# A change to a kernel

A Trainium2 kernel in raw Bass. Each change is traced through the code before it is run; then its result is given, and at the end why.

## The inputs

From the reference program:

~~~python
D_MODEL = 1024
BATCH = 1
SEQ = 128
DEPTH = 2
DEC_BATCH = 1
DEC_SEQ = 512
PAST_LEN = 128
GRID_W = 64
N_EVEN = (DEPTH + 1) // 2
N_ODD = DEPTH // 2
N_MOD = 6
RMS_EPS = 1e-6
ROPE_THETA = 10000.0
NEG_INF = -1e30
Q_BLOCK = 128
CONV_DIM = 512
CONV_W = 3
HEAD_DIM_B = 64
N_HEADS_B = 8
N_KV_B = 2
WINDOW = 128
BAND_BLOCK = 128
EVEN_IN = 3 * CONV_DIM + (N_HEADS_B + 2 * N_KV_B) * HEAD_DIM_B
EVEN_OUT = CONV_DIM + N_HEADS_B * HEAD_DIM_B
N_HEADS_C = 8
Q_LORA = 384
KV_LORA = 256
NOPE_C = 64
ROPE_C = 32
V_DIM_C = 64
MLA_SCALE = (NOPE_C + ROPE_C) ** -0.5
CHUNK = 128
N_GROUPS_D = 4
GROUP_DIM_D = 128
D_D = N_GROUPS_D * GROUP_DIM_D
ODD_IN = Q_LORA + KV_LORA + ROPE_C + 2 * D_D
ODD_OUT = N_HEADS_C * V_DIM_C + D_D
PEER_HEADS = 8
PEER_DK = 256
N_KEYS = 128
N_EXPERTS = N_KEYS * N_KEYS
PEER_TOPK = 16
PEER_BLOCK = 128
kernel_name = "hybrid_diffusion_prefix_step"
~~~

The reference program's inputs, by name, type and shape:

~~~text
x_prompt: float32 [1, 128, 1024]
x_sample: float32 [1, 512, 1024]
cache_attn_k: float32 [1, 1, 128, 2, 64]
cache_attn_v: float32 [1, 1, 128, 2, 64]
cache_mla_ckv: float32 [1, 1, 128, 256]
cache_mla_krope: float32 [1, 1, 128, 32]
c: float32 [1, 1024]
c_ctx: float32 [1024]
w_mod: float32 [2, 1024, 6144]
b_mod: float32 [2, 6144]
g_norm1: float32 [2, 1024]
g_norm2: float32 [2, 1024]
ev_w_in: float32 [1, 1024, 2304]
ev_conv_w: float32 [1, 3, 512]
ev_sink: float32 [1, 8]
ev_w_out: float32 [1, 1024, 1024]
od_w_in: float32 [1, 1024, 1696]
od_g_qnorm: float32 [1, 384]
od_w_uq: float32 [1, 384, 768]
od_g_kvnorm: float32 [1, 256]
od_w_ukv: float32 [1, 256, 1024]
od_g_sgu: float32 [1, 512]
od_w_spatial: float32 [1, 4, 128, 128]
od_b_spatial: float32 [1, 4, 128]
od_w_out: float32 [1, 1024, 1024]
peer_wq: float32 [2, 1024, 2048]
peer_subkeys: float32 [2, 8, 2, 128, 128]
peer_u: float32 [2, 16384, 1024]
peer_v: float32 [2, 16384, 1024]
g_final: float32 [1024]
~~~

## The kernel

This version passes the check below. Parts that the changes do not touch are left out, as marked.

~~~python
import concourse.bass as bass
from concourse import mybir
from contextlib import ExitStack
P = 128
D, KD = 1024, 8
NP_TOK, NL_TOK = 128, 512
T, NT = 640, 5
HALF = 320
NKEY, PICKS = 128, 128
NH = 8
EPS = 1e-6
SCALE_B, SCALE_C = 64.0 ** -0.5, 96.0 ** -0.5
SPLIT, FOUND = 8, 8
GROUP = 4
NEG = -1.0e30
def plan():
    chunks, products = [], []
    def add(layer, kind, n, made=1, size=1024, together=False):
        first = len(products)
        for i in range(n):
            if not together:
                first = len(products)
            if not together or i == n - 1:
                products.extend([(layer, kind, i, j, len(chunks)) for j in range(made)])
            chunks.append((layer, kind, i, size, first, first + made))
    add(0, "in", 18)
    add(0, "out", 8)
    add(0, "wq", 16)
    add(0, "u", 128)
    add(0, "v", 128, made=0)
    add(1, "dzv", 4, made=3, together=True)
    add(1, "in", 10)
    add(1, "ukv_v", 1, made=3)
    add(1, "head", 8, made=2, size=3 * 96 + 2 * 128)
    add(1, "out", 8)
    add(1, "wq", 16)
    add(1, "u", 128)
    add(1, "v", 128, made=0)
    return chunks, products
CHUNKS, PRODUCTS = plan()
def slots():
    slot, before, loads, had = [], [], [], {}
    start = {l: next(n for n, c in enumerate(CHUNKS) if c[:2] == (l, "u")) for l in range(2)}
    for n, chunk in enumerate(CHUNKS):
        w = (n - start[chunk[0]]) % SPLIT
        last, count = had.get(w, (None, 0))
        slot.append(w)
        before.append(last)
        loads.append(count + 1)
        had[w] = n, count + 1
    return slot, before, loads
SLOT, BEFORE, LOADS = slots()
def chunk_at(layer, kind):
    return next(n for n, c in enumerate(CHUNKS) if c[0] == layer and c[1] == kind)
def product_at(layer, kind):
    return next(n for n, c in enumerate(PRODUCTS) if c[0] == layer and c[1] == kind)
def build(nc, a):
    F, R, U32, BF = mybir.dt.float32, mybir.dt.float32r, mybir.dt.uint32, mybir.dt.bfloat16
    ALU, ACT, AX = mybir.AluOpType, mybir.ActivationFunctionType, mybir.AxisListType
    ctx = ExitStack()
    with ctx:
        slab_bytes = 212 * 1024 - 4480
        slab = ctx.enter_context(nc.sbuf_tensor("slab", [P, slab_bytes // 4], F))
        base = nc.sbuf_base - slab_bytes
        end = [base]
        def at(name, shape, off, dt=F):
            return nc.alloc_sbuf_tensor_at(name, shape, dt, offset=off)
        def sb(name, shape, dt=F):
            size = 4
            for n in shape[1:]:
                size *= n
            if dt == BF:
                size //= 2
            off = end[0]
            end[0] += (size + 31) // 32 * 32
            return at(name, shape, off, dt)
        def sem(name):
            return ctx.enter_context(nc.semaphore(name))
        SPOTS = NKEY * P * NL_TOK
        BY_DVE = 10
        FIRST_MOD = 16
        x = sb("x", [P, KD, T])
        act_at = end[0]
        a_hi = sb("a_hi", [P, KD, T], R)
        a_lo = sb("a_lo", [P, KD, T], R)
        w_hi = sb("w_hi", [P, SPLIT, 1024], R)
        w_in = sb("w_in", [P, SPLIT, 1024])
        w_lo = at("w_lo", [P, SPLIT, 1024], end[0] - SPLIT * 4096, R)
        ident = sb("ident", [P, P])
        ones = sb("ones", [P, P])
        iota = sb("iota", [P, P])
        iota_b = sb("iota_b", [P, P], BF)
        mask_at = end[0]
        mask = sb("mask", [P, 384])
        perm = sb("perm", [P, P])
        rope_at = end[0]
        rope = sb("rope", [P, 2, NL_TOK])
        mod = sb("mod", [P, 2, 48, 2])
        b_mod = sb("b_mod", [P, 2, 48])
        g_norm = sb("g_norm", [P, 5, KD])
        gain = sb("gain", [P, 4, KD, 2])
        mod_v = sb("mod_v", [P, 3, 2])
        sink = sb("sink", [P, NH])
        conv_w = sb("conv_w", [P, 4, 3])
        g_small = sb("g_small", [P, 5])
        stat = sb("stat", [P, 4, 8])
        ss = sb("ss", [P, 8])
        c_cols = sb("c_cols", [P, KD, 2])
        tok = sb("tok", [P, 1])
        tokens, asides = sb("tokens", [P, NT - 1]), sb("asides", [P, NT - 1])
        tmp_at = end[0]
        tmp = sb("tmp", [P, 2, T])
        rstd = sb("rstd", [P, T])
        picks = at("picks", [P, 3, NT, PICKS], tmp_at)
        a_out_at = end[0]
        a_out = sb("a_out", [P, 2, T])
        work = end[0]
        room = base + slab_bytes - work
        assert room >= 62464, room
        y = at("y", [P, KD, T], work)
        kT = at("kT", [P, 768], work + 20480)
        vt = at("vt", [P, 6, P], work + 23552)
        u_pad = at("u_pad", [P, 648], work + 26624)
        gate_c = at("gate_c", [P, T], work + 29216)
        conv = at("conv", [P, 642], work + 31776)
        s_sb = at("s_sb", [P, 4, 512], work + 36416)
        pt_sb = at("pt_sb", [P, 2, 512], work + 44608)
        vv = at("vv", [P, NT, 512], work + 20480)
        vt1 = at("vt1", [P, 6, 512], work + 20480)
        cq = at("cq", [P, 3, T], work + 32768)
        ckv = at("ckv", [P, 2, T], work + 40448)
        ckv_old = at("ckv_old", [P, 2, P], work + 45568)
        kr = at("kr", [32, T], work + 46592)
        kr_rope = at("kr_rope", [32, 2, NL_TOK], work + 49152)
        p_sb = at("p_sb", [P, 2, T], work + 46592)
        pt1 = at("pt1", [P, T], work + 51712)
        ws_t = at("ws_t", [P, 4, P], work)
        b_s = at("b_s", [1, 4, P], work + 2048)
        g_sgu = at("g_sgu", [P, 512], work + 4096)
        cq_hi = at("cq_hi", [P, 3, T], act_at, R)
        cq_lo = at("cq_lo", [P, 3, T], act_at + 7680, R)
        ckv_hi = at("ckv_hi", [P, 2, 768], act_at + 15360, R)
        ckv_lo = at("ckv_lo", [P, 2, 768], act_at + 21504, R)
        k_head = at("k_head", [96, 2, 768], act_at + 27648)
        q_head = at("q_head", [96, 2, T], act_at + 33792)
        c_all = at("c_all", [P, 2, D], work + 54272)
        w_mod = at("w_mod", [P, BY_DVE, D], act_at)
        w_mod0 = at("w_mod0", [P, FIRST_MOD - BY_DVE, D], work)
        w_mod_b = at("w_mod_b", [P, 2, D], work + 36416)
        w_mod_d = [at(f"w_mod_d{i}", [P, D], (work + 49152, tmp_at)[i]) for i in range(2)]
        w_mod_c = at("w_mod_c", [P, 3, D], work + 20480)
        w_mod_v = [at(f"w_mod_v{i}", [P, D], act_at + 32768 + 4096 * i) for i in range(2)]
        w_mod_u = at("w_mod_u", [P, 4, D], work + 16384)
        unread_u = at("unread_u", [P, 2, D], work + 32768)
        unread = at("unread", [P, D], a_out_at)
        scores = at("scores", [P, NT, 16, NKEY], work)
        subk = at("subk", [P, 16, NKEY], work + 40960)
        cand = at("cand", [P, NH, 16, 16], work + 40960)
        top_v = at("top_v", [P, 16, 16], work + 49152)
        top_i = at("top_i", [P, 16, 16], work + 50176, U32)
        top_f = at("top_f", [P, 16, 16], work + 51200)
        best = at("best", [P, NH, 16], work + 52224)
        place = at("place", [P, NH, 16], work + 52736, U32)
        part_i = at("part_i", [P, NH, 16], work + 53248, U32)
        part_f = at("part_f", [P, NH, 16], work + 53760)
        gate_v = at("gate_v", [P, NT - 1, PICKS], work + 8192)
        spot_i = at("spot_i", [P, NT - 1, PICKS], work + 10240, U32)
        spot, repeated = at("spot", [P, PICKS], work + 49152), at("repeated", [P, PICKS], work + 49664)
        aside, some = at("aside", [P, PICKS], work + 50176), at("some", [P, PICKS], work + 50688)
        same = at("same", [P, 16 * 112], work + 40960)
        zeros = [at(f"zeros{l}", [P, NL_TOK], work + (34368, 54272)[l]) for l in range(2)]
        ag = at("ag", [P, 4, 2, NL_TOK], work)
        p_his = at("p_his", [P, SPLIT, NL_TOK], act_at, R)
        p_los = at("p_los", [P, SPLIT, NL_TOK], act_at + 16384, R)
        found = at("found", [P, FOUND, D], work + 16384)
        total = at("total", [P, D], a_out_at)
        unread_v = at("unread_v", [P, D], tmp_at)
        where = at("where", [P, 2, PICKS], work + 45056)
        where_i = at("where_i", [P, 2, PICKS], rope_at, U32)
        pick_act = at("pick_act", [P, PICKS], rope_at + 1024)
        part_now = at("part_now", [P, 8], rope_at + 1536)
        p_out = [at("p_out0", [P, 512], mask_at), at("p_out1", [P, 512], rope_at + 2048)]
        l_out = [at(f"l_out{i}", [P, NL_TOK], a_out_at + 2048 * i) for i in range(2)]
        gate_d = [nc.dram_tensor(f"gate_d{l}", (SPOTS + NL_TOK * PICKS, 1), F, kind="Internal").ap() for l in range(2)]
        gate_rows = [t[0:SPOTS].rearrange("(c p t) o -> c p (t o)", c=NKEY, p=P) for t in gate_d]
        act_p = [nc.dram_tensor(f"act_p{l}", (NKEY * P * NP_TOK, 1), F, kind="Internal").ap() for l in range(2)]
        act_p_rows = [t.rearrange("(t e) o -> t (e o)", t=NP_TOK) for t in act_p]
        acc = [ctx.enter_context(nc.psum_tensor(f"acc{i}", [P, 2, 512], F)) for i in range(2)]
        aux = [ctx.enter_context(nc.psum_tensor(f"aux{i}", [P, 2, 512], F)) for i in range(2)]
        const_in = sem("const_in")
        const1_in, cache_in, cache1_in = sem("const1_in"), sem("cache_in"), sem("cache1_in")
        raw_in = [sem(f"raw_in{i}") for i in range(SPLIT)]
        hi_done, lo_done, slot_ready = sem("hi_done"), sem("lo_done"), sem("slot_ready")
        made = sem("made")
        taken = [sem(f"taken{i}") for i in range(2)]
        mod_in = [sem(f"mod_in{i}") for i in range(FIRST_MOD)]
        mod_b_in = [sem(f"mod_b_in{i}") for i in range(2)]
        mod_d_in = [sem(f"mod_d_in{i}") for i in range(2)]
        mod_c_in = [sem(f"mod_c_in{i}") for i in range(3)]
        x_in, ones_in, c_cols_in, c_ready = sem("x_in"), sem("ones_in"), sem("c_cols_in"), sem("c_ready")
        mod_pe_used = sem("mod_pe_used")
        mod_used, silu_ready = sem("mod_used"), sem("silu_ready")
        mod_v_in = [sem(f"mod_v_in{i}") for i in range(2)]
        mod_u_in, mod_u_used = [sem(f"mod_u_in{i}") for i in range(4)], sem("mod_u_used")
        mod_v_used, mod_v_sum, c_in = sem("mod_v_used"), sem("mod_v_sum"), sem("c_in")
        dve_step, modulated = sem("dve_step"), sem("modulated")
        sq_ready, sq_used = sem("sq_ready"), sem("sq_used")
        var_ready, rstd_ready = sem("var_ready"), sem("rstd_ready")
        h_ready, hi_ready, lo_ready = sem("h_ready"), sem("hi_ready"), sem("lo_ready")
        rope_done, rope_applied = sem("rope_done"), sem("rope_applied")
        s_done, s_read = sem("s_done"), sem("s_read")
        neg_ready, e_ready, p_ready = sem("neg_ready"), sem("e_ready"), sem("p_ready")
        pt_done, pt_ready, pv_done, pv_read = sem("pt_done"), sem("pt_ready"), sem("pv_done"), sem("pv_read")
        state_out = sem("state_out")
        mix_done, mix_read, vv_ready = sem("mix_done"), sem("mix_read"), sem("vv_ready")
        conv_ready, ss_ready, ss_inv, ss_root = sem("conv_ready"), sem("ss_ready"), sem("ss_inv"), sem("ss_root")
        lat_norm, lat_hi, lat_lo, kr_ready = sem("lat_norm"), sem("lat_hi"), sem("lat_lo"), sem("kr_ready")
        sc_done, sc_read = sem("sc_done"), sem("sc_read")
        subk_in = sem("subk_in")
        shifted, exp_done, picks_ready = sem("shifted"), sem("exp_done"), sem("picks_ready")
        zero_ready, zero_out = sem("zero_ready"), [sem(f"zero_out{l}") for l in range(2)]
        spots_ready, spots_out = sem("spots_ready"), [sem(f"spots_out{t}") for t in range(NT - 1)]
        a_st = [sem(f"a_stored{i}") for i in range(2)]
        ag_in = [sem(f"ag_in{i}") for i in range(4)]
        p_made, p_hi, p_lo = sem("p_made"), sem("p_hi"), sem("p_lo")
        v_done, v_taken, v_sum = sem("v_done"), sem("v_taken"), sem("v_sum")
        hi_v, lo_v, where_ready = sem("hi_v"), sem("lo_v"), sem("where_ready")
        found_in = [sem(f"found_in{i}") for i in range(FOUND)]
        act_in = [sem(f"act_in{i}") for i in range(2)]
        made_p, taken_p = sem("made_p"), sem("taken_p")
        p_st = [sem(f"p_stored{i}") for i in range(2)]
        part_ready, added, total_turned = sem("part_ready"), sem("added"), sem("total_turned")
        y_ready, y_out = sem("y_ready"), sem("y_out")
        block = ctx.enter_context(nc.Block())
        N_CONST, N_CONST1 = 10, 5
        MODS_U = 16
        MODS_AT = 14 * SPLIT
        MODS_LATE = 8
        MODS_B, MODS_D, MODS_C = range(16, 26), range(26, 32), range(32, 40)
        B_BESIDE, D_BESIDE = range(1, 6), (8, 9, 11, 12, 14, 16)
        C_BESIDE = {25: (0, 5), 26: (5, 6), 27: (6, 7), 28: (7, 8)}
        D_AT = (4, 10, 12, 19, 21, 28)
        LATE = SPLIT
        SPLIT_BOTH = NKEY - LATE + NKEY
        ROUTED = (1, 2, 3, 4, 0)
        EXP_AT = (12, 32, 56, 80, 104)
        ZEROS = 16
        OUT = {l: product_at(l, "out") for l in range(2)}
        WQ = {l: product_at(l, "wq") for l in range(2)}
        UM = {l: product_at(l, "u") for l in range(2)}
        IN = {l: product_at(l, "in") for l in range(2)}
        DZV = product_at(1, "dzv")
        UKV, HEAD = product_at(1, "ukv_v"), product_at(1, "head")
        UC = {l: chunk_at(l, "u") for l in range(2)}
        VC = {l: chunk_at(l, "v") for l in range(2)}
        A_ALL = (NKEY // 2, NKEY // 2)
        BODIES = NKEY // SPLIT
        NUNIT = NT * NH
        OCTETS = PICKS // 8
        FOURS = NKEY // GROUP
        V_BANKS = [(b, h) for b in ("aux1", "aux0", "acc0", "acc1") for h in range(2)]
        ADDS = [("latent", k) for k in range(4)] + [("prompt", k) for k in range(4)] + \
               [(side, k) for k in range(4, KD) for side in ("latent", "prompt")]
        SQ = [0, 8, 16, 24, 27, 29, 37]
        CONV_FIRST, CONV_EVERY = 2, 3
        MIXED_AT = [34, 35, 36, 37, 38, 39, 40]
        UNITS0 = [(j, s, b) for j in range(4) for s in range(2) for b in range(NT)]
        def local(b):
            lo, hi = max(1, b - 1), min(4, b + 1)
            return lo + 1, hi - lo + 1
        def key_tiles(b):
            return [1] if b == 0 else [0] + [local(b)[0] + c for c in range(local(b)[1])]
        def s_bank(u):
            return aux[0][:, u % 2, :]
        def conv_done(v):
            c = CONV_FIRST + v // CONV_EVERY
            return c if v >= 0 and v % CONV_EVERY == CONV_EVERY - 1 and c < 12 else None
        def keys_of(b):
            return P if b == 0 else P + local(b)[1] * P
        def halves(t):
            return t.rearrange("p (h t) -> p h t", h=2)
        def wait(eng, s, value):
            if not isinstance(value, int) or value > 0:
                eng.wait_ge(s, value)
        def has_taken(eng, m):
            eng.wait_ge(taken[m % 2], m // 2 + 1)
        def split_by_pool(n):
            return n + 1 - SPLIT_BOTH * CHUNKS[n][0]
        def input_by_both(l, c):
            return SPLIT_BOTH * l + c - LATE + 1
        def value_by_both(l, c):
            return SPLIT_BOTH * l + NKEY - LATE + c + 1
        def last_use(n):
            layer, kind, i, size, first, past = CHUNKS[n]
            if kind == "v":
                return v_done, NKEY * layer + i + 1
            if kind == "u":
                return made_p, NKEY // GROUP * layer + i // GROUP + 1
            return made, past
        def v_bank(dt):
            name, h = V_BANKS[dt]
            return {"aux1": aux[1], "aux0": aux[0], "acc0": acc[0], "acc1": acc[1]}[name][:, h, :]
        def landing(slot, size=1024):
            return w_in[:, slot, 0:size]
        def source(n):
            layer, kind, i, size = CHUNKS[n][:4]
            if kind in ("u", "v"):
                return a[kind][layer, i]
            if kind == "wq":
                return a["wq"][layer, i]
            if kind == "head":
                return a["head"][i]
            if kind == "dzv":
                return a["in1"][i]
            if kind == "in" and layer == 1:
                return a["in1"][4 + i]
            if kind == "ukv_v":
                return a["ukv_v"]
            return a[f"{kind}{layer}"][i]
        @block.sync
        def _(sp):
            def load_chunk(n):
                if BEFORE[n] is not None:
                    sp.wait_ge(*last_use(BEFORE[n]))
                sp.dma_start(landing(SLOT[n], CHUNKS[n][3]), source(n)).then_inc(raw_in[SLOT[n]], 16)
            for n in range(2):
                load_chunk(n)
            for n in range(BY_DVE):
                if n < FIRST_MOD - BY_DVE:
                    sp.dma_start(w_mod0[:, n], a["w_mod0"][n]).then_inc(mod_in[BY_DVE + n], 16)
                sp.dma_start(w_mod[:, n], a["w_mod"][0, n]).then_inc(mod_in[n], 16)
            def used(tile):
                return tile + 1 - (FIRST_MOD - BY_DVE)
            for l in range(2):
                for n in range(0 if l else 1, len(CHUNKS)):
                    if CHUNKS[n][0] == l and CHUNKS[n][1] not in ("u", "v"):
                        if n >= 2:
                            load_chunk(n)
                        if l == 0 and n in B_BESIDE:
                            for k in MODS_B[2 * (n - 1):2 * n]:
                                if n > 1:
                                    sp.wait_ge(mod_used, used(k - 2))
                                sp.dma_start(w_mod_b[:, k % 2], a["w_mod"][0, k]).then_inc(mod_b_in[k % 2], 16)
                        if l == 0 and n in D_BESIDE:
                            i = D_BESIDE.index(n)
                            if i == 0:
                                sp.wait_ge(lo_ready, KD)
                            if i >= 2:
                                sp.wait_ge(mod_used, used(MODS_D[i - 2]))
                            sp.dma_start(w_mod_d[i % 2][:], a["w_mod"][0, MODS_D[i]]).then_inc(mod_d_in[i % 2], 16)
                        if l == 0 and n in C_BESIDE:
                            for i in range(*C_BESIDE[n]):
                                if i == 0:
                                    sp.wait_ge(pv_done, NUNIT)
                                    sp.wait_ge(conv_ready, 4)
                                    sp.wait_ge(state_out, 32)
                                if i >= 3:
                                    sp.wait_ge(mod_used, used(MODS_C[i - 3]))
                                sp.dma_start(w_mod_c[:, i % 3], a["w_mod"][0, MODS_C[i]]).then_inc(mod_c_in[i % 3], 16)
                def load_inputs(i, u):
                    if isinstance(i, int) and i == 0:
                        sp.wait_ge(*last_use(BEFORE[UC[l] + u]))
                    else:
                        sp.wait_ge(made_p, FOURS * l + u // GROUP - 1 + 2 * i)
                    sp.dma_start(landing(u), a["u"][l, bass.ds(u + SPLIT * i, 1)].rearrange("o p n -> (o p) n"))\
                      .then_inc(raw_in[u], 16)
                def load_modulation(t):
                    if t >= 4:
                        sp.wait_ge(mod_u_used, t - 3)
                    rows = a["w_mod"][0, 40 + t] if t < MODS_LATE else a["w_mod"][1, t - MODS_LATE]
                    sp.dma_start(w_mod_u[:, t % 4, :], rows).then_inc(mod_u_in[t % 4], 16)
                for u in range(SPLIT):
                    load_inputs(0, u)
                with sp.Fori(1, MODS_AT // SPLIT if l == 0 else BODIES) as i:
                    for u in range(SPLIT):
                        load_inputs(i, u)
                if l == 0:
                    sp.wait_ge(shifted, NT)
                    for t in range(4):
                        load_modulation(t)
                    for c in range(MODS_AT, NKEY):
                        load_inputs(c // SPLIT, c % SPLIT)
                        load_modulation(c - MODS_AT + 4)
                    for t in range(NKEY - MODS_AT + 4, MODS_LATE + MODS_U):
                        load_modulation(t)
                def load_values(c, u):
                    slot = u
                    sp.dma_start(landing(slot), a["v"][l, bass.ds(c, 1)].rearrange("o p n -> (o p) n"))\
                      .then_inc(raw_in[slot], 16)
                def load_ag(c, u):
                    if not (isinstance(c, int) and c < 4):
                        sp.wait_ge(p_lo, NKEY * l + c - 3)
                    for w, rows in enumerate((a["act_s"][l, bass.ds(c, 1), :, P:T], gate_rows[l][bass.ds(c, 1)])):
                        sp.dma_start(ag[:, u % 4, w], rows.rearrange("o p n -> (o p) n")).then_inc(ag_in[u % 4], 16)
                for u in range(GROUP):
                    sp.wait_ge(*last_use(BEFORE[VC[l] + u]))
                    load_values(u, u)
                for t in range(NT - 1):
                    sp.wait_ge(spots_out[t], 16 * PICKS * (l + 1))
                for s in range(2):
                    sp.wait_ge(a_st[s], 16 * (A_ALL[s] * l + SPLIT // 2))
                for u in range(GROUP):
                    load_ag(u, u)
                for u in range(GROUP, SPLIT):
                    sp.wait_ge(*last_use(BEFORE[VC[l] + u]))
                    load_values(u, u)
                for s in range(2):
                    sp.wait_ge(a_st[s], 16 * A_ALL[s] * (l + 1))
                if l == 0:
                    for u in range(2):
                        sp.dma_start(w_mod_v[u][:], a["w_mod"][1, MODS_U + u]).then_inc(mod_v_in[u], 16)
                for u in range(GROUP, SPLIT):
                    load_ag(u, u)
                with sp.Fori(1, BODIES) as i:
                    for u in range(SPLIT):
                        load_ag(u + SPLIT * i, u)
                        sp.wait_ge(v_done, NKEY * l - SPLIT + u + 1 + SPLIT * i)
                        load_values(u + SPLIT * i, u)
                        if l == 0 and u in (0, 4):
                            sp.wait_ge(mod_v_used, 2 * i + u // 4 - 1)
                            sp.dma_start(w_mod_v[u // 4][:], a["w_mod"][1, bass.ds(MODS_U + u // 4 + 2 * i, 1)]
                                         .rearrange("o p n -> (o p) n")).then_inc(mod_v_in[u // 4], 16)
            for k in range(KD):
                sp.wait_ge(y_ready, k + 1)
                sp.dma_start(a["y"][:, k, :], y[:, k, :]).then_inc(y_out, 16)
            sp.wait_ge(y_out, 16 * KD)
            sp.wait_ge(state_out, 16 * 4)
        @block.gpsimd
        def _(pool):
            def low(count, slot, size):
                pool.wait_ge(hi_done, count)
                pool.tensor_tensor(w_lo[:, slot, 0:size], landing(slot, size),
                                   w_hi[:, slot, 0:size].bitcast(F), ALU.subtract).then_inc(lo_done, 1)
            def split_chunk(n):
                slot, size = SLOT[n], CHUNKS[n][3]
                pool.wait_ge(raw_in[slot], 16 * LOADS[n])
                pool.tensor_copy(w_hi[:, slot, 0:size], landing(slot, size)).then_inc(hi_done, 1)
                low(split_by_pool(n), slot, size)
            def split_loop(l):
                first = UC[l]
                with pool.Fori(0, LATE // SPLIT) as i:
                    for u in range(SPLIT):
                        n = first + u
                        pool.wait_ge(raw_in[u], 16 * LOADS[n] + 16 * i)
                        pool.sem_inc(slot_ready, 1)
                        pool.tensor_copy(w_hi[:, u, :], landing(u)).then_inc(hi_done, 1)
                        low(split_by_pool(n) + SPLIT * i, u, 1024)
            rows_of_v = a["v"].rearrange("l c p n -> (l c p) n")
            def fetch_row(l, k):
                if PICKS * l + k >= FOUND:
                    pool.wait_ge(added, PICKS * l + k - FOUND + 1)
                pool.indirect_dma_start(found[:, k % FOUND, :], None, rows_of_v,
                                        bass.IndirectOffsetOnAxis(ap=where_i[:, 0, k:k + 1], axis=0))\
                    .then_inc(found_in[k % FOUND], 16)
            def fetch_act(l, k):
                pool.indirect_dma_start(pick_act[:, k:k + 1], None, act_p[l],
                                        bass.IndirectOffsetOnAxis(ap=where_i[:, 1, k:k + 1], axis=0))\
                    .then_inc(act_in[k // 4 % 2], 16)
            def values_of(l):
                pool.wait_ge(where_ready, l + 1)
                for t in range(NT - 1):
                    pool.wait_ge(spots_out[t], 16 * PICKS * (l + 1))
                for k in range(FOUND):
                    fetch_row(l, k)
                for k in range(2):
                    pool.wait_ge(p_st[k], 16 * FOURS // 2 * (l + 1))
                for k in range(PICKS):
                    if k % 4 == 0 and k >= 8:
                        pool.wait_ge(part_ready, 2 * OCTETS * l + k // 4 - 1)
                    if k % 4 == 0:
                        for j in range(k, k + 4):
                            fetch_act(l, j)
                    if k >= FOUND:
                        fetch_row(l, k)
            def scatter_gates(l):
                pool.wait_ge(zero_out[l], 16 * ZEROS)
                for n in range(NT - 1):
                    pool.wait_ge(spots_ready, (NT - 1) * l + n + 1)
                    for k in range(PICKS):
                        pool.indirect_dma_start(gate_d[l], bass.IndirectOffsetOnAxis(ap=spot_i[:, n, k:k + 1], axis=0),
                                                gate_v[:, n, k:k + 1], None).then_inc(spots_out[n], 16)
            pool.memset(zeros[0][:], 0.0).then_inc(zero_ready, 1)
            for l in range(2):
                if l:
                    pool.wait_ge(mod_v_used, 48 - MODS_U)
                    pool.memset(zeros[1][:], 0.0).then_inc(zero_ready, 1)
                for n in range(len(CHUNKS)):
                    if CHUNKS[n][0] == l and CHUNKS[n][1] not in ("u", "v"):
                        if n == 2:
                            pool.wait_ge(lo_ready, KD)
                        split_chunk(n)
                split_loop(l)
                scatter_gates(l)
                values_of(l)
        @block.tensor
        def _(pe):
            def begin(m):
                pe.wait_ge(lo_done, split_by_pool(PRODUCTS[m][4]))
                if m >= 2:
                    pe.wait_ge(taken[m % 2], m // 2)
                return acc[m % 2], SLOT[PRODUCTS[m][4]]
            def linear_step(out, w, width, k, kt, hi, lo, n, off=0):
                wh = w_hi[:, w, off + k * width:off + (k + 1) * width]
                wl = w_lo[:, w, off + k * width:off + (k + 1) * width]
                pe.matmul(out, wh, hi[:, k, n], start=(k == 0), stop=False)
                pe.matmul(out, wh, lo[:, k, n], start=False, stop=False)
                return pe.matmul(out, wl, hi[:, k, n], start=False, stop=(k == kt - 1))
            def linear(out, w, width, kt, hi, lo, n, off=0):
                for k in range(kt):
                    mm = linear_step(out, w, width, k, kt, hi, lo, n, off)
                return mm
            def by_feature(m, width=P, kt=KD, hi=a_hi, lo=a_lo, cols=HALF, off=0):
                bank, w = begin(m)
                for h in range(2):
                    mm = linear(bank[0:width, h, 0:cols], w, width, kt, hi, lo,
                                slice(h * cols, (h + 1) * cols), off)
                mm.then_inc(made, 1)
            def conv_steps():
                for m in range(IN[0] + 6 + CONV_FIRST, IN[0] + 18):
                    bank, w = begin(m)
                    for h in range(2):
                        for k in range(KD):
                            mm = linear_step(bank[:, h, 0:HALF], w, P, k, KD, a_hi, a_lo,
                                             slice(h * HALF, (h + 1) * HALF))
                            if h == 1 and k == KD - 1:
                                mm.then_inc(made, 1)
                            yield
            def by_feature_pair(m, ready):
                pair = [begin(m), begin(m + 1)]
                for k in range(KD):
                    pe.wait_ge(lo_ready, ready + k + 1)
                    for bank, w in pair:
                        for h in range(2):
                            mm = linear_step(bank[:, h, 0:HALF], w, P, k, KD, a_hi, a_lo,
                                             slice(h * HALF, (h + 1) * HALF))
                        if k == KD - 1:
                            mm.then_inc(made, 1)
            def by_token(m, tiles, width, kt=KD, hi=a_hi, lo=a_lo, weights=None, ready=None):
                bank, w = begin(m)
                flat = bank[:].rearrange("p a n -> p (a n)")
                weights = weights or (lambda t, k: t[:, w, k * width:(k + 1) * width])
                order = [(j, k) for j in range(len(tiles)) for k in range(kt)]
                if ready is not None:
                    order.sort(key=lambda jk: jk[1])
                for j, k in order:
                    if ready is not None and j == 0:
                        pe.wait_ge(lo_ready, ready + k + 1)
                    n = slice(tiles[j] * P, tiles[j] * P + P)
                    out = flat[:, j * width:(j + 1) * width]
                    pe.matmul(out, hi[:, k, n], weights(w_hi, k), start=(k == 0), stop=False)
                    pe.matmul(out, lo[:, k, n], weights(w_hi, k), start=False, stop=False)
                    mm = pe.matmul(out, hi[:, k, n], weights(w_lo, k), start=False, stop=(k == kt - 1))
                mm.then_inc(made, 1)
            norms = [0]
            def norm_sum(k, tiles=KD):
                i = norms[0]
                if k == 0 and i:
                    pe.wait_ge(var_ready, i)
                q = SQ[i] + k
                pe.wait_ge(sq_ready, q + 1)
                for h in range(2):
                    mm = pe.matmul(aux[0][:, h, 0:HALF], ones[:], tmp[:, q % 2, h * HALF:(h + 1) * HALF],
                                   start=(k == 0), stop=(k == tiles - 1), skip_group_check=True)
                mm.then_inc(sq_used, 1)
                if k == tiles - 1:
                    norms[0] += 1
            def norm_sums(tiles=KD):
                for k in range(tiles):
                    norm_sum(k, tiles)
            def rope_turn(i, m, src, rows=P):
                has_taken(pe, m)
                if i >= 2:
                    pe.wait_ge(rope_applied, i - 1)
                pe.matmul(aux[1][0:rows, i % 2, :], perm[0:rows, 0:rows], src, start=True, stop=True)\
                  .then_inc(rope_done, 1)
            def scores_of(u):
                j, s, b = UNITS0[u]
                rows = slice(64 * s, 64 * s + 64)
                if u >= 2:
                    pe.wait_ge(s_read, u - 1)
                q = y[rows, 4 + j, b * P:(b + 1) * P]
                bank = s_bank(u)
                if b == 0:
                    pe.matmul(bank[:, 0:P], q, kT[rows, P:2 * P], start=True, stop=True).then_inc(s_done, 1)
                else:
                    lo, n = local(b)
                    pe.matmul(bank[:, 0:P], q, kT[rows, 0:P], start=True, stop=True)
                    pe.matmul(bank[:, P:P + n * P], q, kT[rows, lo * P:(lo + n) * P], start=True, stop=True)\
                      .then_inc(s_done, 1)
            pe.wait_ge(ones_in, 16)
            pe.wait_ge(c_ready, 1)
            def modulate_columns(tile):
                pe.wait_ge(mod_in[BY_DVE + tile], 16)
                for kt in range(KD):
                    mm = pe.matmul(aux[1][:, 0, 2 * tile:2 * tile + 2], w_mod0[:, tile, kt * P:(kt + 1) * P],
                                   c_cols[:, kt, :], start=(kt == 0), stop=(kt == KD - 1))
                mm.then_inc(mod_pe_used, 1)
            for tile in range(3):
                modulate_columns(tile)
            norm_sums()
            for tile in range(3, FIRST_MOD - BY_DVE):
                modulate_columns(tile)
            by_feature_pair(IN[0], 0)
            for m in range(IN[0] + 2, IN[0] + 6):
                if m == IN[0] + 5:
                    by_token(m, range(NT), P)
                else:
                    by_feature(m)
            for i in range(5):
                rope_turn(i, IN[0] + i, y[:, 4 + i, NP_TOK:T] if i < 4 else kT[:, 2 * P:6 * P])
            for m in range(IN[0] + 6, IN[0] + 6 + CONV_FIRST):
# ... lines 612 to 674 left out
                def latent_steps(m0, w, taken_value, split, split_value):
                    pe.wait_ge(split, split_value)
                    pe.wait_ge(taken[m0 % 2], taken_value)
                    for k in range(KD):
                        mm = linear_step(acc[0][:, m0 % 2, :], w, P, k, KD, a_hi, a_lo, slice(P, T))
                        if k == KD - 1:
                            mm.then_inc(made, 1)
                        yield
# ... lines 683 to 704 left out
                def by_pool(c):
                    return split_by_pool(UC[l] + c)
                def by_both(c):
                    return input_by_both(l, c)
                def early(i):
                    for c in (0, GROUP):
                        four_chunks(c, i, SPLIT, lo_done, by_pool)
                def late(i):
                    for c in (LATE, LATE + GROUP):
                        four_chunks(c, i, SPLIT, lo_v, by_both)
# ... lines 715 to 719 left out
                def value_step(dt, u, start, stop):
                    w = u
                    wh, wl = w_hi[:, w, dt * P:(dt + 1) * P], w_lo[:, w, dt * P:(dt + 1) * P]
                    pe.matmul(v_bank(dt), wh, p_his[:, u, :], start=start, stop=False)
                    pe.matmul(v_bank(dt), wh, p_los[:, u, :], start=False, stop=False)
                    return pe.matmul(v_bank(dt), wl, p_his[:, u, :], start=False, stop=stop)
                def chunk_ready(i, u):
                    pe.wait_ge(p_lo, NKEY * l + u + 1 + SPLIT * i)
                    pe.wait_ge(lo_v, value_by_both(l, u) + SPLIT * i)
# ... lines 729 to 813 left out
            def head_turn(h):
                has_taken(pe, HEAD + 2 * h)
                pe.matmul(acc[1][0:96, 0, :], perm[0:96, 0:96], q_head[:, h % 2, NP_TOK:T],
                          start=True, stop=True).then_inc(rope_done, 1)
# ... lines 818 to 880 left out
            def squares(src, tiles=KD, complete=None):
                for k in range(tiles):
                    q = SQ[norm[0]] + k
                    if complete:
                        complete(k)
                    if q >= 2:
                        act.wait_ge(sq_used, q - 1)
                    act.activation(tmp[:, q % 2, :], src[:, k, :], ACT.Square).then_inc(sq_ready, 1)
            def root():
                act.wait_ge(var_ready, norm[0] + 1)
                act.activation(rstd[:], rstd[:], ACT.Sqrt).then_inc(rstd_ready, 1)
                norm[0] += 1
# ... lines 893 to 902 left out
            def take(m, out, in_, func=ACT.Copy):
                act.wait_ge(made, m + 1)
                act.activation(out, in_, func).then_inc(taken[m % 2], 1)
            def feature(m, width=P, cols=HALF):
                return acc[m % 2][0:width, :, 0:cols]
# ... lines 908 to 925 left out
            def take_conv(c):
                m, j = IN[0] + 6 + c, c // 3
                if c % 3 == 0:
                    take(m, halves(y[:, j, :]), feature(m))
                elif c % 3 == 1:
                    if j:
                        has_taken(act, m - 2)
                    take(m, halves(gate_c[:]), feature(m))
            for c in range(CONV_FIRST):
                take_conv(c)
            def store_zeros(l, n):
                if n == 0:
                    act.wait_ge(zero_ready, l + 1)
                keys = slice(NKEY // ZEROS * n, NKEY // ZEROS * (n + 1))
                act.dma_start(gate_rows[l][keys].rearrange("e p t -> p e t"),
                              zeros[l][:].unsqueeze(1).to_broadcast([P, NKEY // ZEROS, NL_TOK]))\
                   .then_inc(zero_out[l], 16)
# ... lines 943 to 997 left out
                def activation(slot, m0, made_value, stores, taken_value, c):
                    out = l_out[slot]
                    act.wait_ge(made, made_value)
                    wait(act, a_st[slot], 16 * stores)
                    act.activation(out[:], acc[0][:, m0 % 2, :], ACT.Gelu_apprx_tanh).then_inc(taken[m0 % 2], 1)
                    act.wait_ge(taken[m0 % 2], taken_value)
                    act.dma_start(a["act_s"][l, bass.ds(c, 1), :, P:T].rearrange("o p n -> (o p) n"), out[:])\
                       .then_inc(a_st[slot], 16)
                def prompt(g, k):
                    act.wait_ge(made_p, FOURS * l + g + 1)
                    if not (isinstance(g, int) and g < 2 and l == 0):
                        act.wait_ge(p_st[k], 16 * (FOURS // 2) * l + 8 * (g - k))
                    act.activation(p_out[k][:], acc[1][:, k, :], ACT.Gelu_apprx_tanh).then_inc(taken_p, 1)
                    act.wait_ge(taken_p, FOURS * l + g + 1)
                    act.dma_start(act_p_rows[l][:, bass.ds(4 * P * g, 4 * P)], p_out[k][:]).then_inc(p_st[k], 16)
                def high_u(c, i):
                    act.wait_ge(raw_in[c % SPLIT], 16 * LOADS[UC[l] + c % SPLIT] + 16 * (c // SPLIT) + 16 * i)
                    act.activation(w_hi[:, c % SPLIT, :], landing(c % SPLIT), ACT.Copy).then_inc(hi_v, 1)
# ... lines 1016 to 1027 left out
                def exponentials(n):
                    act.wait_ge(shifted, NT * l + n + 1)
                    gate_in = picks[:, 2, ROUTED[n], :]
                    act.activation(gate_in, gate_in, ACT.Exp).then_inc(exp_done, 1)
                def bodies(first, past):
                    with act.Fori(0, past - first) as i:
                        for g in (2 * first, 2 * first + 1):
                            group(g, i, True)
# ... lines 1036 to 1042 left out
                def high_v(i, u):
                    slot = u
                    act.wait_ge(raw_in[slot], 16 * LOADS[VC[l] + u] + 16 * i)
                    act.activation(w_hi[:, slot, :], landing(slot), ACT.Copy).then_inc(hi_v, 1)
                def high_p(i, u):
                    n = NKEY * l + u + SPLIT * i
                    act.wait_ge(p_made, n + 1)
                    if isinstance(i, int) and i == 0:
                        act.wait_ge(made_p, FOURS * (l + 1))
                    else:
                        act.wait_ge(v_done, n - SPLIT + 1)
                    act.activation(p_his[:, u, :], ag[:, u % 4, 0, :], ACT.Copy).then_inc(p_hi, 1)
# ... lines 1055 to 1073 left out
            def x_complete(l):
                return lambda k: act.wait_ge(v_taken, 16 * l + ADDS.index(("prompt", k)) + 1)
# ... lines 1076 to 1107 left out
            def take_gating(c):
                m = IN[1] + 6 + c
                take(m, halves(y[:, 4 + c, :]), feature(m), ACT.Gelu_apprx_tanh)
# ... lines 1111 to 1139 left out
            def take_head(h, which):
                m = HEAD + 2 * h + which
                act.wait_ge(made, m + 1)
                out, rows, cols = ((q_head[:, h % 2, :], 96, HALF), (k_head[0:64, h % 2, :], 64, 384))[which]
                act.activation(halves(out), acc[1][0:rows, :, 0:cols], ACT.Copy).then_inc(taken[m % 2], 1)
# ... lines 1145 to 1174 left out
        def _(dve):
            steps = [0]
            def note(ins):
                ins.then_inc(dve_step, 1)
                steps[0] += 1
            def settle():
                dve.wait_ge(dve_step, steps[0])
            def step(ins):
                note(ins)
                settle()
            norm = [0]
            def variance(tiles=KD):
                dve.wait_ge(sq_used, SQ[norm[0]] + tiles)
                step(dve.tensor_scalar(halves(rstd[:]), aux[0][:, :, 0:HALF], 1.0 / (P * tiles), EPS,
                                       ALU.mult, ALU.add))
                dve.reciprocal(rstd[:], rstd[:]).then_inc(var_ready, 1)
                norm[0] += 1
                dve.wait_ge(rstd_ready, norm[0])
# ... lines 1193 to 1212 left out
            def rotate(i, src, bank, cos_sin, mult_rows=P):
                t = rstd[0:mult_rows, 0:NL_TOK]
                dve.wait_ge(rope_done, i + 1)
                note(dve.tensor_tensor(t, bank, cos_sin[:, 1, :], ALU.mult))
                step(dve.tensor_tensor(src, src, cos_sin[:, 0, :], ALU.mult))
                dve.tensor_tensor(src, src, t, ALU.add).then_inc(rope_applied, 1)
                dve.wait_ge(rope_applied, i + 1)
            def modulate(w, out):
                for c in range(2):
                    ins = dve.tensor_tensor_reduce(out=unread[:], in0=w, in1=c_all[:, c, :],
                                                   scale=1.0, scalar=0.0, op0=ALU.mult, op1=ALU.add,
                                                   accum_out=out[:, c:c + 1])
                    if c == 0:
                        step(ins)
                ins.then_inc(mod_used, 1)
            def add_bias(l, first=0, past=48):
                step(dve.tensor_tensor(mod[:, l, first:past], mod[:, l, first:past],
                                       b_mod[:, l, first:past].unsqueeze(2).to_broadcast([P, past - first, 2]),
                                       ALU.add))
            dve.wait_ge(silu_ready, 1)
            for k in range(BY_DVE):
                dve.wait_ge(mod_in[k], 16)
                modulate(w_mod[:, k, :], mod[:, 0, k, :])
                dve.wait_ge(mod_used, k + 1)
                if k == BY_DVE - 3:
# ... lines 1238 to 1243 left out
            def gains(n):
                row = (1, 4)[n % 2]
                step(dve.scalar_tensor_tensor(gain[:, n], mod[:, n // 2, KD * row:KD * row + KD, :], 1.0,
                                              g_norm[:, n, :].unsqueeze(2).to_broadcast([P, KD, 2]),
                                              ALU.add, ALU.mult))
# ... lines 1249 to 1258 left out
            def modulate_next(tile, w, into, count):
                dve.wait_ge(into, 16 * count)
                modulate(w, mod[:, 0, tile, :])
                dve.wait_ge(mod_used, tile + 1 - (FIRST_MOD - BY_DVE))
# ... lines 1263 to 1278 left out
            def conv_sum(j):
                step(dve.tensor_scalar(conv[:], u_pad[:, 0:642], conv_w[:, j, 0:1], None, ALU.mult))
                for w in (1, 2):
                    step(dve.scalar_tensor_tensor(conv[:], u_pad[:, w:w + 642], conv_w[:, j, w:w + 1], conv[:],
                                                  ALU.mult, ALU.add))
            def conv_out(j):
                has_taken(dve, IN[0] + 6 + 3 * j)
                note(dve.tensor_tensor(y[:, j, 0:P], y[:, j, 0:P], conv[:, 0:P], ALU.mult))
                dve.tensor_tensor(y[:, j, P:T], y[:, j, P:T], conv[:, 130:642], ALU.mult).then_inc(conv_ready, 1)
            def low_part(k, s):
                dve.wait_ge(hi_ready, KD * s + k + 1)
                dve.tensor_tensor(a_lo[:, k, :], y[:, k, :], a_hi[:, k, :].bitcast(F), ALU.subtract)\
                   .then_inc(lo_ready, 1)
# ... lines 1292 to 1330 left out
                def modulate_c(i):
                    modulate_next(MODS_C[i], w_mod_c[:, i % 3, :], mod_c_in[i % 3], i // 3 + 1)
# ... lines 1333 to 1372 left out
            def low_u(l, c):
                dve.wait_ge(hi_v, input_by_both(l, c))
                dve.tensor_tensor(w_lo[:, c % SPLIT, :], landing(c % SPLIT), w_hi[:, c % SPLIT, :].bitcast(F),
                                  ALU.subtract).then_inc(lo_v, 1)
            def route(l):
                four = [P, NH, 16, 16]
                lows, spent = [LATE], [-35.0]
                def lows_to(past):
                    while lows[0] < past:
                        low_u(l, lows[0])
                        lows[0] += 1
                def spend(us):
                    spent[0] += us
                    while spent[0] > 5.3:
                        spent[0] -= 5.3
                        lows_to(min(lows[0] + 1, NKEY))
                def route_tile(t):
                    def data(h):
                        return scores[:, t, h, :]
# ... lines 1392 to 1472 left out
                if l == 0:
                    for t in range(NKEY - MODS_AT, MODS_LATE + MODS_U):
                        modulate_u(t)
                    dve.wait_ge(mod_u_used, MODS_LATE + MODS_U)
                    add_bias(0, 40, 48)
                step(dve.scalar_tensor_tensor(where[:, 0, :], picks[:, 1, 0, :], float(P), picks[:, 0, 0, :],
                                              ALU.mult, ALU.add))
                step(dve.tensor_scalar(where[:, 1, :], where[:, 0, :], tok[:, 0:1], None, ALU.add))
                if l:
                    step(dve.tensor_scalar(where[:, 0, :], where[:, 0, :], float(NKEY * P), None, ALU.add))
                dve.tensor_copy(where_i[:], where[:]).then_inc(where_ready, 1)
            def experts(l):
                def form(i, k):
                    n = NKEY * l + k + SPLIT * i
                    dve.wait_ge(ag_in[k % 4], 32 * (32 * l + k // 4 + 1) + 64 * i)
                    dve.tensor_tensor(ag[:, k % 4, 0, :], ag[:, k % 4, 0, :], ag[:, k % 4, 1, :], ALU.mult)\
                       .then_inc(p_made, 1)
                def low_p(i, k):
                    n = NKEY * l + k + SPLIT * i
                    dve.wait_ge(p_hi, n + 1)
                    dve.tensor_tensor(p_los[:, k, :], ag[:, k % 4, 0, :], p_his[:, k, :].bitcast(F), ALU.subtract)\
                       .then_inc(p_lo, 1)
                def modulate_v(i, s):
                    dve.wait_ge(mod_v_in[s], 16 + 16 * i)
                    for c in range(2):
                        wait(dve, mod_v_sum, 2 * s + c + 4 * i)
                        dve.tensor_tensor_reduce(out=unread_v[:], in0=w_mod_v[s][:], in1=c_all[:, c, :], scale=1.0,
                                                 scalar=0.0, op0=ALU.mult, op1=ALU.add,
                                                 accum_out=mod_v[:, s, c:c + 1]).then_inc(mod_v_sum, 1)
                    dve.wait_ge(mod_v_sum, 2 * s + 2 + 4 * i)
                    dve.tensor_copy(mod[:, 1, bass.ds(MODS_U + s + 2 * i, 1), :], mod_v[:, s:s + 1, :])\
                       .then_inc(mod_v_used, 1)
                def low_v(i, u):
                    slot = u
                    dve.wait_ge(hi_v, value_by_both(l, u) + SPLIT * i)
                    dve.tensor_tensor(w_lo[:, slot, :], landing(slot), w_hi[:, slot, :].bitcast(F),
                                      ALU.subtract).then_inc(lo_v, 1)
                def parts(q, half):
                    dve.wait_ge(act_in[half], 64 * (OCTETS * l + 1) + 64 * q)
                    cols = slice(4 * half, 4 * half + 4)
                    dve.tensor_tensor(part_now[:, cols], pick_act[:, bass.ds(8 * q + 4 * half, 4)],
                                      picks[:, 2, 0, bass.ds(8 * q + 4 * half, 4)], ALU.mult)\
                       .then_inc(part_ready, 1)
                    dve.wait_ge(part_ready, 2 * OCTETS * l + half + 1 + 2 * q)
# ... lines 1517 to 1542 left out
                def body(i):
                    for u in range(SPLIT):
                        half = (u // 4 + 1) % 2
                        chunk(i, u, i - 1 if half else i, half)
# ... lines 1547 to 1570 left out
                if l == 0:
                    dve.wait_ge(mod_v_used, 48 - MODS_U)
            out_and_route(0)
            route(0)
# ... lines 1575 to 1619 left out
            def turn_head(h):
                rotate(6 + h, q_head[:, h % 2, NP_TOK:T], acc[1][0:96, 0, :], rope[0:96], 96)
# ... lines 1622 to 1645 left out
def constants():
    import numpy as np
    f = np.float32
    out = {"ident": np.eye(P, dtype=f), "ones": np.ones((P, P), f),
           "iota": np.tile(np.arange(NKEY, dtype=f), (P, 1))}
    q, k = np.arange(P)[:, None], np.arange(3 * P)[None, :]
    out["mask"] = np.where(np.abs(k - P - q) <= P, 0.0, NEG).astype(f)
    def tables(dr):
        n = dr // 4
        freqs = np.power(f(10000.0), -np.arange(n, dtype=f) / f(n)).astype(f)
        t = np.arange(NL_TOK)
        row, col = (t // 64).astype(f), (t % 64).astype(f)
        ang = np.concatenate([row[:, None] * freqs, col[:, None] * freqs], axis=1).astype(f)
        cos, sin = np.cos(ang).astype(f).T, np.sin(ang).astype(f).T
        return np.concatenate([cos, cos]), np.concatenate([-sin, sin])
    def swap(dr):
        return np.roll(np.eye(dr, dtype=f), dr // 2, axis=0)
    cos, sin = tables(64)
    out["rope0"] = np.stack([np.tile(cos, (2, 1)), np.tile(sin, (2, 1))], axis=1)
# ... lines 1665 to 1674 left out
def layout(i):
    import numpy as np
    def chunks(w, n=None):
        k, m = w.shape[0] // P, w.shape[1] // P
        return w.reshape(k, P, m, P).transpose(2, 1, 0, 3).reshape(m, P, k * P)
    def columns(v):
        return v.reshape(-1, P).T
    def features(t):
        return t.T.reshape(t.shape[1] // P, P, t.shape[0]).transpose(1, 0, 2)
    o = {}
    o["x"] = features(np.concatenate([i["x_prompt"][0], i["x_sample"][0]]))
    o["c_all"] = np.broadcast_to(np.stack([i["c_ctx"], i["c"][0]]), (P, 2, D))
    o["w_mod"] = i["w_mod"].transpose(0, 2, 1).reshape(2, 48, P, D)
    o["w_mod0"] = chunks(i["w_mod"][0][:, 10 * P:16 * P])
    o["c_cols"] = np.stack([columns(i["c_ctx"]), columns(i["c"][0])], axis=2)
    o["b_mod"] = i["b_mod"].reshape(2, 48, P).transpose(2, 0, 1)
# ... lines 1691 to 1723 left out
_OUTS = {"y": (P, KD, T), "new_k": (P, P), "new_v": (P, P), "new_ckv": (P, 2, P), "new_kr": (32, P)}
def kernel(**inputs):
# ... lines 1726 to 1734 left out
    for name, v in data.items():
        v = _np.ascontiguousarray(v)
        arrays[f"in_{name}"] = v
        args[name] = nc.dram_tensor(f"in_{name}", v.shape, _mybir.dt.from_np(v.dtype), kind="ExternalInput").ap()
    for name, shape in _OUTS.items():
        args[name] = nc.dram_tensor(f"out_{name}", shape, f32, kind="ExternalOutput").ap()
    for name in ("act_s", "gate_s"):
        args[name] = nc.dram_tensor(name, (2, NKEY, P, T), f32, kind="Internal").ap()
# ... lines 1743 to 1751 left out
~~~

## The check

Each version is built for the chip and then run in the instruction-level simulator with its race detector on. The run must end, and the outputs must be finite and agree with the reference within bounds. A version can fail by a data race, a semaphore race, a deadlock, NaN or inf, wrong values, a read of memory that it has not written, or a refusal by the build. The simulator fills memory that was never written with NaN and refuses most reads of bytes that still belong to an earlier tile.

## Change 1, to the kernel above

~~~diff
--- before.py
+++ after.py
@@ -149,7 +149,7 @@
         w_mod_b = at("w_mod_b", [P, 2, D], work + 36416)
         w_mod_d = [at(f"w_mod_d{i}", [P, D], (work + 49152, tmp_at)[i]) for i in range(2)]
         w_mod_c = at("w_mod_c", [P, 3, D], work + 20480)
-        w_mod_v = [at(f"w_mod_v{i}", [P, D], act_at + 32768 + 4096 * i) for i in range(2)]
+        w_mod_v = [at(f"w_mod_v{i}", [P, D], work + 46080 + 4096 * i) for i in range(2)]
         w_mod_u = at("w_mod_u", [P, 4, D], work + 16384)
         unread_u = at("unread_u", [P, 2, D], work + 32768)
         unread = at("unread", [P, D], a_out_at)
@@ -392,6 +392,10 @@
                         sp.wait_ge(p_lo, NKEY * l + c - 3)
                     for w, rows in enumerate((a["act_s"][l, bass.ds(c, 1), :, P:T], gate_rows[l][bass.ds(c, 1)])):
                         sp.dma_start(ag[:, u % 4, w], rows.rearrange("o p n -> (o p) n")).then_inc(ag_in[u % 4], 16)
+                if l == 0:
+                    sp.wait_ge(where_ready, 1)
+                    for u in range(2):
+                        sp.dma_start(w_mod_v[u][:], a["w_mod"][1, MODS_U + u]).then_inc(mod_v_in[u], 16)
                 for u in range(GROUP):
                     sp.wait_ge(*last_use(BEFORE[VC[l] + u]))
                     load_values(u, u)
@@ -406,9 +410,6 @@
                     load_values(u, u)
                 for s in range(2):
                     sp.wait_ge(a_st[s], 16 * A_ALL[s] * (l + 1))
-                if l == 0:
-                    for u in range(2):
-                        sp.dma_start(w_mod_v[u][:], a["w_mod"][1, MODS_U + u]).then_inc(mod_v_in[u], 16)
                 for u in range(GROUP, SPLIT):
                     load_ag(u, u)
                 with sp.Fori(1, BODIES) as i:
~~~

### Trace

1. The diff, in order.
 - Hunk 1 moves `w_mod_v[0..1]` from `act_at + 32768 + 4096*i` to `work + 46080 + 4096*i`.
 - Hunk 2 adds, for `l == 0`, before the value preloads on the sync queue: `sp.wait_ge(where_ready, 1)`, then two DMAs into `w_mod_v[0]` and `w_mod_v[1]`, each incrementing `mod_v_in[u]` by 16.
 - Hunk 3 removes the same two DMAs from after the `a_st` waits.

2. Extents, in bytes past `work`. Each `[P, D]` fp32 tile takes 4096 bytes. `w_mod_v[0]` is 46080..50176 and `w_mod_v[1]` is 50176..54272. `c_all` begins at 54272 and ends at 62464, which the `room >= 62464` assertion covers. The new tiles therefore end exactly where `c_all` starts, and space is not at issue.

3. Does the added wait deadlock? `where_ready` is incremented by `dve.tensor_copy(where_i[:], where[:])` after `modulate_u` and `mod_u_used` reaching 24. The sync queue issued every `load_modulation(t)` up to t = 23, and every `u` chunk up to 127, before the new wait. The printed lines leading to `where_ready` need no value chunk, `ag` load or `mod_v_in`. Parts of `route` and `route_tile` are left out. On the printed lines no cycle appears.

4. Counts on `mod_v_in`: the first loads give 16 each. `modulate_v(i, s)` waits for 16 + 16*i, so 16 at i = 0, 32 at i = 1 and 256 at i = 15. The loop loads with i = 1..15 add one 16 per slot each. The reload wait is `2*i + u//4 - 1`: 1 for slot 0 at i = 1, 2 for slot 1, and 29 and 30 at i = 15. Moving the initial loads leaves these values unchanged.

5. Is anything used by the router still live at the new address? `where` is 2*128*4 = 1024 bytes at 45056..46080, ending just below `w_mod_v[0]`. `cand` ends at 49152, `same` at 48128, while `top_v` through `part_f` and `spot` through `some` lie at 49152 and up. These names are routing scratch, and `where_ready` comes after the `where` steps on the Vector queue, each followed by `settle()`. The unprinted routing lines cannot be checked further. `w_mod_u` (16384..32768) and `unread_u` (32768..40960) do not touch the new range.

6. What becomes live after `where_ready`? `ag` is 4*2*512*4 = 16384 bytes at 0..16384, clear of it. `found` is `at("found", [P, FOUND, D], work + 16384)` with FOUND = 8: 32768 bytes, 16384..49152. Slot 7 begins at 16384 + 7*4096 = 45056 and ends at 49152. `w_mod_v[0]` begins at 46080. The two share 46080..49152, or 3072 bytes on every partition.

7. Who writes slot 7? `values_of(0)` on the pool queue waits `where_ready` >= 1 and `spots_out[t]` >= 2048 for four tiles, then runs `fetch_row(0, k)` for k = 0..7. At k = 7 the condition `PICKS * l + k >= FOUND` is 7 >= 8, false, so no `added` wait is made. The indirect DMA writes `found[:, 7, :]` and increments `found_in[7]`.

8. Does anything order that write with the sync DMA into `w_mod_v[0]`? The sync DMA waits only for `where_ready`. `spots_out` comes from the pool's own scatters and carries nothing of `mod_v_in[0]`. The pool never waits on `mod_v_in` or `mod_v_used` before these fetches; its wait `mod_v_used, 48 - MODS_U` stands in the `l = 1` branch. Both writes can be in flight together. The Trainium skill's DMA page says that nothing orders DMAs across the 16 engines, and that the usable order is the completion semaphore. None links this pair.

9. Do later trips separate them? At k = 15, `fetch_row` waits `added` >= 8 and writes slot 7 again; k = 23 up to 127 repeat it, 16 writes in all. The sync queue rewrites `w_mod_v[0]` at i = 1..15, gated by `mod_v_used`. The Vector engine reads `w_mod_v[0]` after `mod_v_in[0]` only. The consumer of `found` is in left-out lines, but its later waits cannot order the first pair of writes. At the old address, `p_his` and `p_los` occupy `act_at`..`act_at + 32768`, so `w_mod_v` sat above them and away from `found`.

10. Remaining place: `zeros[1]` is 54272..56320, above the new tiles, and its memset waits for `mod_v_used` 32. That access stays clear.

11. Weighing: the sync load of `w_mod_v[0]` and the pool fetch into `found[:, 7, :]` write 3072 common bytes per partition with no wait between them, on every schedule. Corrupted modulation or value rows would follow, but the unordered write pair is met first. The forecast is a data race in SBUF.

Verdict before the run: it fails with a data race (chance of passing: 3 in 100).

### Result

The version failed with a data race.

~~~text
RaceCondition: Single-core race (core 0)
WRITE(found_140) without proper synchronization with prior op WRITE(w_mod_v0_113) that updates mod_v_in0 to 16, but this WRITE only waited on mod_v_in0 >= 0. Both are SDMA packets (numbered per (queue, engine) ring, over the whole run, in the order their producers registered them): prior is packets on HWDGE queue of SP (qSPDynamicHW) engines 0,1,2,3,4,5,6,7,8,9,10,11,12,13,14,15 (#234 on engine 0); current is packets on SWDGE queue 0 (qPoolDynamic) engines 0,1,2,3,4,5,6,7,8,9,10,11,12,13,14,15 (#519 on engine 0): different DMA queues, and nothing but a waited semaphore orders packets across qu [cut]
Prior Instruction I-460 :  SP DMACopy wait:S[where_ready]>=1 out=[dt.float32@w_mod_v0_113_set:[[1024, 128], [1, 1024]]] in=[dt.float32@in_w_mod_set+8388608:[[1024, 128], [1, 1024]]] queue=qSPDynamicHW mode=Copy oob_is_err=True cce_op=AluOpType.bypass single_packet=False ant_dge_precooked=True  update:S[mod_v_in0]+=16
Current Instruction I-2987 :  PL DMACopy out=[dt.float32@found_140_set+7168:[[8192, 128], [1, 1024]]] in=[dt.float32@in_v_set:[[1024, 32768], [1, 1024]], dt.uint32@where_i_144_set+7:[[256, 128], [1, 1]], R[Pool_last_index_2985]] queue=qPoolDynamic mode=Copy oob_is_err=True cce_op=AluOpType.bypass single_packet=False ant_dge_precooked=False  update:S[found_in7]+=16
~~~

## Trying a fix

Steps 6 to 8 found this fault: I-460 is the early load of `w_mod_v0`, I-2987 the fetch into `found` slot 7, offset 7168, and its wait on `mod_v_in0` is 0. A disjoint address is needed; `tmp_at` offers it once `unread_v` moves.

~~~diff
--- before.py
+++ after.py
@@ -150,5 +150,5 @@
         w_mod_d = [at(f"w_mod_d{i}", [P, D], (work + 49152, tmp_at)[i]) for i in range(2)]
         w_mod_c = at("w_mod_c", [P, 3, D], work + 20480)
-        w_mod_v = [at(f"w_mod_v{i}", [P, D], work + 46080 + 4096 * i) for i in range(2)]
+        w_mod_v = [at(f"w_mod_v{i}", [P, D], (tmp_at, work + 50176)[i]) for i in range(2)]
         w_mod_u = at("w_mod_u", [P, 4, D], work + 16384)
         unread_u = at("unread_u", [P, 2, D], work + 32768)
@@ -175,5 +175,5 @@
         found = at("found", [P, FOUND, D], work + 16384)
         total = at("total", [P, D], a_out_at)
-        unread_v = at("unread_v", [P, D], tmp_at)
+        unread_v = at("unread_v", [P, D], act_at + 32768)
         where = at("where", [P, 2, PICKS], work + 45056)
         where_i = at("where_i", [P, 2, PICKS], rope_at, U32)
@@ -1495,4 +1495,5 @@
                        .then_inc(p_lo, 1)
                 def modulate_v(i, s):
+                    dve.wait_ge(made_p, FOURS)
                     dve.wait_ge(mod_v_in[s], 16 + 16 * i)
                     for c in range(2):
~~~

`w_mod_v0` takes the first 4096 bytes at `tmp_at`, below the live `picks[:, 2, 0]` at 5120; `w_mod_v1` stays at 50176, past `found`. `unread_v` lies above `p_los`, and the wait for `made_p` 32 keeps it behind the last reads of `a_lo`. The old load position implied that count, so a deadlock is unlikely. Left-out users of `tmp` or `picks` are the remaining risk, likely small. Chance of passing: 85 in 100.

The patched version passed the check.

The run confirms that the new addresses end the reported race and that the check finds no deadlock; the patched version was not run on a chip. The patch cures the fault and keeps both early loads. In exchange, `modulate_v` waits for `made_p` to reach 32, which the old load position already implied. That this count covers the latent reads of `a_lo` rests on the left-out `four_chunks`. No run tested that wait alone.

## Why change 1 failed

The deciding rule comes from the message and the Trainium skill's DMA page: only a waited completion semaphore orders DMAs across queues. Before the change the tile needed none against `found`, for it lay at `act_at + 32768`, outside that buffer and just above `p_los`.

A chip is exposed too: the first fetch into slot 7, at k = 7, waits on no `added`, and nothing orders it with the early load of `w_mod_v[0]`. For the later pairs, no printed line makes the slot 7 fetches (k = 15, 23, ... 127) wait directly on `mod_v_in[0]`, or the reloads of `w_mod_v[0]` wait on `found_in[7]`. The Vector lines that raise `added` are left out and may order some of these pairs. Where a pair stays unordered, it can spoil modulation or value rows. Not run.

The trace in hindsight. The forecast was right, and by the reported cause. Steps 6 to 8 decided it, and they hold.

One side remark in step 9 is false: "reads `w_mod_v[0]` after `mod_v_in[0]` only". `modulate_v` also waits on `mod_v_sum`, for example 1 before the second column at i = 0. That does not order the DMA writes.

Steps 3 and 5 rested partly on left-out routing lines. The patched version keeps the added wait and passes, so the wait is met. It also keeps `w_mod_v[1]` at 50176..54272 with its early load, and the check found no unordered reader there. For 46080..50176 no passing run settles step 5's doubt, since the patched version moved that tile away.

To carry over. When a prefetch buffer moves to a new offset or its load moves earlier, compare its byte range with every slot of each buffer that is live while it is in use. Where the ranges share bytes, find the wait that orders the accesses, readers as well as writers; between DMAs on different queues a wait that rests on the first one's full completion count does this.
